# A change to a kernel

A Trainium2 kernel in Tile. Each change is traced through the code before it is run; then its result is given, and at the end why.

## The inputs

From the reference program:

~~~python
D_MODEL = 1024
BATCH = 1
SEQ = 1024
DEPTH = 1
RET_HEADS = 4
RET_HEAD_DIM = 128
RET_WIDTH = RET_HEADS * RET_HEAD_DIM
RET_CHUNK = 128
ROPE_BASE = 10000.0
SGU_GROUPS = 4
SGU_GROUP_DIM = 128
SGU_WIDTH = SGU_GROUPS * SGU_GROUP_DIM
SGU_CHUNK = 128
MIX_WIDTH = RET_WIDTH + SGU_WIDTH
PROJ_WIDTH = 4 * RET_WIDTH + 2 * SGU_WIDTH
D_FF = 2816
CONV_WIDTH = 3
EPS = 1e-6
kernel_name = "hymba_style_retention_sgu_convffn"
_first_inputs = setup_inputs
_narrow_inputs = setup_inputs
_drawn_inputs = setup_inputs
def setup_inputs(seed: int = 0) -> dict:
    key = jax.random.key(seed)
    ks = jax.random.split(key, 16)
    f32 = jnp.float32
    nrm = lambda k, shape, scale: jax.random.normal(k, shape, f32) * scale
    return {
        "x": nrm(ks[0], (BATCH, SEQ, D_MODEL), 1.0),
        "mix_norm_g": 1.0 + nrm(ks[1], (DEPTH, D_MODEL), 0.01),
        "w_in": nrm(ks[2], (DEPTH, D_MODEL, PROJ_WIDTH), D_MODEL ** -0.5),
        "ret_norm_g": 1.0 + nrm(ks[3], (DEPTH, RET_WIDTH), 0.01),
        "sgu_ln_g": 1.0 + nrm(ks[4], (DEPTH, SGU_GROUPS, SGU_GROUP_DIM), 0.01),
        "sgu_ln_b": nrm(ks[5], (DEPTH, SGU_GROUPS, SGU_GROUP_DIM), 0.01),
        "sgu_w_s": nrm(ks[6], (DEPTH, SGU_GROUPS, SGU_CHUNK, SGU_CHUNK), SGU_CHUNK ** -0.5),
        "sgu_b_s": 1.0 + nrm(ks[7], (DEPTH, SGU_GROUPS, SGU_CHUNK), 0.01),
        "w_out": nrm(ks[8], (DEPTH, MIX_WIDTH, D_MODEL), MIX_WIDTH ** -0.5),
        "ffn_norm_g": 1.0 + nrm(ks[9], (DEPTH, D_MODEL), 0.01),
        "w_up": nrm(ks[10], (DEPTH, D_MODEL, 2 * D_FF), D_MODEL ** -0.5),
        "conv_w": nrm(ks[11], (DEPTH, CONV_WIDTH, 2 * D_FF), CONV_WIDTH ** -0.5),
        "conv_b": nrm(ks[12], (DEPTH, 2 * D_FF), 0.01),
        "w_down": nrm(ks[13], (DEPTH, D_FF, D_MODEL), D_FF ** -0.5),
        "final_norm_g": 1.0 + nrm(ks[14], (D_MODEL,), 0.01),
    }
def setup_inputs(seed=0):
    import zlib
    import numpy as np
    out = dict(_first_inputs(seed))
    spreads = {}
    factors = {'mix_norm_g': 5.241,
     'ret_norm_g': 8.0,
     'sgu_ln_g': 8.0,
     'sgu_ln_b': 8.0,
     'sgu_b_s': 8.0,
     'ffn_norm_g': 8.0,
     'conv_b': 8.0,
     'final_norm_g': 5.738}
    for name, (base, spread) in spreads.items():
        noise = np.random.default_rng([zlib.crc32(name.encode()), seed]).standard_normal(out[name].shape)
        drawn = base * np.exp(spread * noise) if base else spread * noise
        out[name] = __import__('jax').numpy.asarray(drawn.astype(out[name].dtype))
    for name, factor in factors.items():
        out[name] = (out[name] * factor).astype(out[name].dtype)
    return out
def setup_inputs(seed=0):
    out = dict(_narrow_inputs(seed))
    wider = {'ret_norm_g': 8.2,
     'sgu_ln_g': 11.4,
     'sgu_ln_b': 10.43,
     'sgu_b_s': 8.06,
     'ffn_norm_g': 5.55,
     'conv_b': 5.52,
     'final_norm_g': 6.42}
    for name, times in wider.items():
        mean = out[name].mean()
        out[name] = (mean + times * (out[name] - mean)).astype(out[name].dtype)
    return out
def setup_inputs(seed=0):
    import zlib
    import numpy as np
    out = dict(_drawn_inputs(seed))
    spreads = {}
    factors = {}
    for name, (base, spread) in spreads.items():
        noise = np.random.default_rng([zlib.crc32(name.encode()), seed]).standard_normal(out[name].shape)
        drawn = base * np.exp(spread * noise) if base else spread * noise
        out[name] = __import__('jax').numpy.asarray(drawn.astype(out[name].dtype))
    for name, factor in factors.items():
        out[name] = (out[name] * factor).astype(out[name].dtype)
    return out
~~~

## The kernel

This version passes the check below. Parts that the changes do not touch are left out, as marked.

~~~python
import math
from contextlib import ExitStack
import numpy as np
import concourse.bass as bass
import concourse.tile as tile
from concourse import mybir
from concourse._compat import with_exitstack
F32 = mybir.dt.float32
F32R = mybir.dt.float32r
AF = mybir.ActivationFunctionType
ALU = mybir.AluOpType
P = 128
D = 1024
S = 1024
KT = D // P
NCH = S // P
NH = 4
NG = 4
FF = 2816
FT = FF // P
HALF = 512
EPS = 1e-6
PAIR = (P, 2, HALF)
CHUNKS = [(0, 6), (6, 12), (12, 18), (18, 22)]
def host_constants():
    f = np.float32
    half = P // 2
    inv = np.power(10000.0, -np.arange(half) / half).astype(f)
    ang = (np.arange(S, dtype=f)[:, None] * inv[None, :]).astype(f)
    cos, sin = np.cos(ang).astype(f), np.sin(ang).astype(f)
    cosT = np.concatenate([cos.T, cos.T], 0)
    sinT = np.concatenate([sin.T, -sin.T], 0)
    lg = np.log(f(1.0) - np.power(f(2.0), f(-5.0) - np.arange(NH, dtype=f))).astype(f)
    pos = np.arange(P, dtype=f)
    diff = pos[None, :] - pos[:, None]
    scale = f(P ** -0.5)
    dm = np.where(diff[None] >= 0, np.exp(lg[:, None, None] * np.maximum(diff, f(0))[None]), f(0)).astype(f)
    maskT = (dm * scale).transpose(1, 0, 2)
    kdec = (np.exp(lg[:, None] * (f(P) - f(1) - pos)[None]).astype(f) * scale).T
    qdec = np.exp(lg[:, None] * (pos + f(1))[None]).astype(f)
    cdec = np.exp(lg * f(P)).astype(f)
    tri = (pos[:, None] <= pos[None, :]).astype(f)
    return {
        "mq": np.ascontiguousarray(np.stack([maskT, np.broadcast_to(qdec[None], (P, NH, P))], 2).astype(f)),
        "rope": np.ascontiguousarray(np.stack([cosT, sinT], 1).astype(f)),
        "kdec": np.ascontiguousarray(kdec.astype(f)),
        "tri": tri,
        "ident": np.eye(P, dtype=f),
        "cdec": [float(c) for c in cdec],
    }
HC = host_constants()
VEC = {"g1": (0, 8), "g2": (8, 8), "gf": (16, 8), "gr": (24, 4), "lng": (28, 4), "kdec": (32, 4), "cw": (36, 132), "cb": (168, 44)}
NVEC = 212
@with_exitstack
def decoder_layer(ctx, tc, io, out):
    nc = tc.nc
    cp = ctx.enter_context(tc.tile_pool(name="cp", bufs=1))
    up = ctx.enter_context(tc.tile_pool(name="up", bufs=38))
    hp = ctx.enter_context(tc.tile_pool(name="hp", bufs=4))
    wp = ctx.enter_context(tc.tile_pool(name="wp", bufs=3))
    sp = ctx.enter_context(tc.tile_pool(name="sp", bufs=2))
    pp = ctx.enter_context(tc.tile_pool(name="pp", bufs=4, space=bass.MemoryType.PSUM))
    dp = ctx.enter_context(tc.tile_pool(name="dp", bufs=1, space=bass.MemoryType.DRAM))
    def U(name, dt=F32, shape=(P, 1024)):
        return up.tile(list(shape), dt, tag="u", name=name)
    def H(name, shape=(P, 512)):
        return hp.tile(list(shape), F32, tag="h", name=name)
    def A(name):
        return pp.tile([P, HALF], F32, tag="acc", name=name, bufs=5)
    def M(name, shape=(P, 512)):
        return pp.tile(list(shape), F32, tag="sm", name=name, bufs=3)
    def W(name):
        return wp.tile([P, 8, P], F32, tag="w", name=name, bufs=4)
    vec = cp.tile([P, NVEC], F32, name="vec")
    ident = cp.tile([P, P], F32, name="ident")
    ones = cp.tile([P, P], F32, name="ones")
    tri = cp.tile([P, P], F32, name="tri")
    epst = cp.tile([P, 1], F32, name="epst")
    mhalf = cp.tile([P, 8], F32, name="mhalf")
    rc1 = cp.tile([P, 8], F32, name="rc1")
    def V(key, j=None):
        o, n = VEC[key]
        return vec[:, o:o + n] if j is None else vec[:, o + j:o + j + 1]
    hs = lambda t, h: t[:, h * HALF:(h + 1) * HALF]
    cut = lambda n: slice(n * P, (n + 1) * P)
    def split_w(src, name, tile=None, eng=None):
        n = src.shape[1]
        if tile:
            wh, wl = tile(name + "h"), tile(name + "l")
        else:
            wh = wp.tile([P, 8, P], F32R, tag="wh", name=name + "h")
            wl = wp.tile([P, 8, P], F32R, tag="wl", name=name + "l")
        nc.scalar.activation(wh[:, :n], src, AF.Copy)
        (eng or nc.vector).tensor_tensor(wl[:, :n], src, wh[:, :n].bitcast(F32), ALU.subtract)
        return wh, wl
    def load_w(src, name, n=KT, tile=None):
        w = W(name)
        nc.sync.dma_start(w[:, :n], src)
        return split_w(w[:, :n], name, tile)
    def split(src, name):
        h, l = U(name + "h", F32R, src.shape), U(name + "l", F32R, src.shape)
        nc.scalar.activation(h, src, AF.Copy)
        nc.vector.tensor_tensor(l, src, h.bitcast(F32), ALU.subtract)
        return h, l
    def mm(ps, w, r):
        wh, wl = w
        n = len(r)
        for k in range(n):
            rh, rl = r[k]
            for t, (a, b) in enumerate(((wh, rh), (wh, rl), (wl, rh))):
                a = a[k] if isinstance(a, list) else a[:, k]
                nc.tensor.matmul(ps, a, b, start=(k == 0 and t == 0), stop=(k == n - 1 and t == 2))
    def product(ps, w, r, start):
        wh, wl = w
        n = len(r)
        todo = [(wh, k, b) for k in range(n) for b in r[k]] + [(wl, k, r[k][0]) for k in range(n)]
        for i, (a, k, b) in enumerate(todo):
            nc.tensor.matmul(ps, a[:, k], b, start=(start and i == 0), stop=(i == 3 * n - 1), skip_group_check=not start)
    def UW(name):
        return U(name, F32, (P, 8, P))
    class Unit:
        def __init__(u, ws, R, name, tile=W, kh=4):
            u.wa, u.wb = ws
            u.kh = kh
            u.a = [u.wa[:, o:o + kh] for o in (0, kh)] if not isinstance(u.wa, list) else u.wa
            u.R, u.name, u.tile = R, name, tile
        def sub(u, o, a, b, op=ALU.subtract, eng=None):
            (eng or nc.vector).tensor_tensor(o, a, b, op)
        def prep(u, src, key, eng=None):
            h, l = split_w(src, u.name + key, eng=eng)
            return [(h[:, o:o + u.kh], l[:, o:o + u.kh]) for o in range(0, src.shape[1], u.kh)]
        def prep_a(u, eng=None):
            u.La = u.prep(u.wa, "a", eng)
        def sums_s(u, eng=None):
            k = u.kh
            u.s = s = u.tile(u.name + "s")[:, :2 * k]
            u.sub(s[:, :k], u.wb[:, :k], u.wb[:, k:], ALU.add, eng)
            u.sub(s[:, k:], s[:, :k], u.a[0], eng=eng)
        def split_s(u):
            u.Ls = u.prep(u.s, "b")
        def prep_s(u):
            u.sums_s()
            u.split_s()
        def sums_t(u, eng=None):
            k = u.kh
            u.t = t = u.tile(u.name + "t")[:, :2 * k]
            u.sub(t[:, k:], u.a[1], u.s[:, k:], eng=eng)
            u.sub(t[:, :k], u.a[0], u.wb[:, :k], eng=eng)
        def split_t(u):
            u.Lt = u.prep(u.t, "c")
        def prep_t(u):
            u.sums_t()
            u.split_t()
        def prep_b(u):
            u.Lb = u.prep(u.wb[:, u.kh:], "d")[0]
        def m1(u, bank=A):
            u.X = bank(u.name + "X")
            product(u.X, u.La[0], u.R["R11"], True)
        def n1(u):
            u.s1 = H(u.name + "p1")
            nc.scalar.activation(u.s1, u.X, AF.Copy)
        def m2(u):
            u.Z = A(u.name + "Z")
            product(u.Z, u.La[1], u.R["R21"], True)
        def n2(u):
            u.ra = U(u.name + "ra")
            u.sub(hs(u.ra, 0), u.Z, u.s1, ALU.add)
        def m5(u):
            u.Y = A(u.name + "Y")
            product(u.Y, u.Ls[0], u.R["T1"], True)
        def n5(u):
            u.s5 = H(u.name + "p5")
            nc.scalar.activation(u.s5, u.Y, AF.Copy)
        def m6(u):
            product(u.X, u.Ls[1], u.R["T2"], False)
        def n6(u):
            u.s6 = H(u.name + "p6")
            nc.scalar.activation(u.s6, u.X, AF.Copy)
        def m3(u):
            product(u.Y, u.Lt[1], u.R["R22"], False)
        def n3(u):
            u.sub(hs(u.ra, 1), u.Y, u.s6, ALU.add)
        def m7(u):
            product(u.X, u.Lt[0], u.R["T3"], False)
        def n7(u):
            u.rb = U(u.name + "rb")
            u.sub(hs(u.rb, 1), u.X, u.s5, ALU.add)
        def m4(u):
            product(u.X, u.Lb, u.R["T4"], False)
        def n4(u):
            nc.scalar.activation(hs(u.rb, 0), u.X, AF.Copy)
        def p(u, i, *k):
            getattr(u, f"m{i}")(*k)
            getattr(u, f"n{i}")()
    def load_pair(srcs, name, tile=W):
        ws = [tile(f"{name}w{j}")[:, :src.shape[1]] for j, src in enumerate(srcs)]
        for w, src in zip(ws, srcs):
            nc.sync.dma_start(w, src)
        return ws
    def finish(u):
        u.prep_s()
        u.p(5)
        u.p(6)
        u.prep_t()
        u.p(3)
        u.p(7)
        u.prep_b()
        u.p(4)
        return u.ra, u.rb
    def unit(srcs, R, name):
        u = Unit(load_pair(srcs, name), R, name)
        u.prep_a()
        u.p(1)
        u.p(2)
        return finish(u)
    def block(R, key, parts):
        R[key] = []
        for j, p in enumerate(parts):
            h, l = split(p, f"{key}{j}")
            R[key] += [(h[:, m], l[:, m]) for m in range(p.shape[1])]
    def sub2(eng, o, a, b):
        for j in range(2):
            eng.tensor_tensor(o[j], a[j], b[j], ALU.subtract)
    def both(us, *names):
        for n in names:
            for u in us:
                u.p(n) if isinstance(n, int) else getattr(u, n)()
# ... lines 228 to 230 left out
    raw = [[U(f"x{half}{j}", F32, PAIR) for j in range(4)] for half in range(2)]
# ... lines 232 to 235 left out
    with tc.manual_schedule(engines={mybir.EngineType.SP}):
        def ldx(half, j):
            nc.sync.dma_start(raw[half][j], io["xT"][:, 2 * j:2 * j + 2, half * HALF:(half + 1) * HALF])
# ... lines 239 to 253 left out
    R = {k: [] for k in ("R11", "R21", "T1", "T2", "R22", "T3", "T4")}
    def hi_lo(key, t, j=None):
        h, l = [U(f"{key}{len(R[key])}{i}", F32R, PAIR) for i in "hl"]
        if j is None:
            nc.scalar.activation(h, t, AF.Copy)
            nc.vector.tensor_tensor(l, t, h.bitcast(F32), ALU.subtract)
        else:
            for m in range(2):
                nc.scalar.activation(h[:, m], t[:, m], AF.Identity, scale=V("g1", 2 * j + m))
            for m in range(2):
                nc.vector.scalar_tensor_tensor(l[:, m], t[:, m], V("g1", 2 * j + m), h[:, m].bitcast(F32), ALU.mult, ALU.subtract)
        R[key] += [(h[:, m], l[:, m]) for m in range(2)]
    def gain(t, j, pool):
        for m in range(2):
            if pool:
                nc.gpsimd.tensor_scalar(t[:, m], t[:, m], V("g1", 2 * j + m), None, ALU.mult)
            else:
                nc.scalar.activation(t[:, m], t[:, m], AF.Identity, scale=V("g1", 2 * j + m))
    a0, b0 = us = [Unit([wk, wq], R, "A0"), Unit([wv, wg], R, "B0", UW)]
    g0 = Unit([wsv, None], R, "G0")
    def split_a(u, j):
        h, l = split_w(u.a[j], f"{u.name}a{j}")
        u.La += [(h, l)]
    def sub(o, a, b):
        nc.vector.tensor_tensor(o, a, b, ALU.subtract)
    xn = []
    ss1 = sp.tile([P, 8], F32, tag="ss", name="ss1")
    def load_xn(a, b):
        for n in range(a, b):
            xn.append(U(f"xn{n}"))
            nc.sync.dma_start(xn[n], io["xN"][:, n])
    def squares(a, b):
        for n in range(a, b):
            nc.scalar.activation(xn[n], xn[n], AF.Square, accum_out=ss1[:, n:n + 1])
    with tc.manual_schedule(engines={mybir.EngineType.PE, mybir.EngineType.DVE, mybir.EngineType.Activation}):
# ... lines 289 to 373 left out
    def rstd_columns(ss, width, name):
        n = ss.shape[1]
        ms = sp.tile([P, 8], F32, tag="ms", name=name + "ms")
        nc.vector.tensor_scalar(ms[:, :n], ss, 1.0 / width, EPS, ALU.mult, ALU.add)
        rc = sp.tile([P, 8], F32, tag="rc", name=name + "rc")
        nc.gpsimd.tensor_tensor(rc[:, :n], ms[:, :n], mhalf[:, :n], ALU.pow)
        return rc
# ... lines 381 to 385 left out
    for half in range(2):
        ps = M(f"r1bc{half}")
# ... lines 388 to 391 left out
    mixd = dp.tile([P, 8, S], F32, name="mixd")
    chunks = lambda t: t.rearrange("p (n c) -> p n c", c=P)
    def rotate(t, b):
        nc.vector.tensor_tensor(b[0:64], t[64:128], rope[1][64:128], ALU.mult)
        nc.vector.tensor_tensor(b[64:128], t[0:64], rope[1][0:64], ALU.mult)
        nc.vector.tensor_tensor(t, t, rope[0], ALU.mult)
        nc.gpsimd.tensor_tensor(t, t, b, ALU.add)
    def small4(name, f, n=4):
        ps = M(name, (P, 4, P))
        for j in range(n):
            f(ps[:, j], j)
        return ps
    def mixed(half):
        cols = slice(half * HALF, (half + 1) * HALF)
        rows = [(0, 2), (4, 6), (2, 3), (6, 7)]
        ld = [U(f"mr{half}{a}", F32, (P, b - a, HALF)) for a, b in rows]
        for t, (a, b) in zip(ld, rows):
            nc.sync.dma_start(t, mixd[:, a:b, cols])
        res = []
        for t, (a, b) in zip(ld, rows):
            hi, lo = split(t, f"mx{half}{a}")
            res += [(hi[:, m], lo[:, m]) for m in range(b - a)]
        return res
    MIX = [0, 1, 4, 5, 2, 6, 3, 7]
    for h in range(NH):
        hc = sp.tile([P, 4, P], F32, tag="hc", name=f"hc{h}")
# ... lines 418 to 422 left out
        for half in range(2):
            pk = small4(f"pk{h}{half}", lambda o, j: nc.tensor.transpose(o, kT[:, cut(half * 4 + j)], ident))
            nc.scalar.activation(kn[:, half * 4:half * 4 + 4], pk, AF.Identity, scale=V("kdec", h))
        for half in range(2):
# ... lines 427 to 433 left out
        for half in range(2):
# ... lines 435 to 445 left out
        ss = sp.tile([P, 8], F32, tag="ss", name=f"oss{h}")
        def attend(n):
            def f(o, j):
                nc.tensor.matmul(o, sT[:, n + j], v[:, n + j], start=True, stop=(n + j == 0))
                if n + j:
                    nc.tensor.matmul(o, qd[:, n + j], st[:, n + j - 1], start=False, stop=True)
            return f
        pos = [small4(f"po{h}{half}", attend(half * 4)) for half in range(2)]
        for half, po in enumerate(pos):
# ... lines 455 to 461 left out
            nc.vector.scalar_tensor_tensor(hs(sg, half), pt.rearrange("p a b -> p (a b)"), V("gr", h), hs(sg, half), ALU.mult, ALU.mult)
# ... lines 463 to 465 left out
        ws, cb = hc[:, 2], hc[:, 3]
        nc.sync.dma_start(ws, io["wsT"][:, g])
        nc.gpsimd.tensor_tensor(ws, ws, tri, ALU.mult)
        lb = sp.tile([P, P], F32, tag="lb", name=f"lb{g}", bufs=1)
# ... lines 470 to 472 left out
        nc.tensor.matmul(pc, lb, ws, start=True, stop=True)
# ... lines 474 to 487 left out
        bst = sp.tile([P, 8, 6], F32, tag="bst", name=f"bst{g}")
        mv = sp.tile([P, 8, 2], F32, tag="mv", name=f"mv{g}")
# ... lines 490 to 500 left out
        for half in range(2):
# ... lines 502 to 506 left out
    class Norm:
        def __init__(u, parts, name):
            u.parts, u.name, u.n = parts, name, parts[0].shape[1]
        def columns(u):
            nb = u.n // P
            pc = M(u.name + "pc", (P, nb))
            for j in range(nb):
                for i, t in enumerate(u.parts):
                    nc.tensor.matmul(pc[:, j:j + 1], t[:, cut(j)], ones[:, :1], start=(i == 0), stop=(i == len(u.parts) - 1))
            rc = sp.tile([P, 8], F32, tag="rc", name=u.name + "rc")
            nc.scalar.activation(rc[:, :nb], pc, AF.Sqrt, scale=1.0 / D, bias=epst)
            nc.vector.reciprocal(rc[:, :nb], rc[:, :nb])
            u.dg = H(u.name + "dg")[:, :u.n].rearrange("p (a b) -> p a b", b=P)
            nc.vector.tensor_tensor(u.dg, ident.unsqueeze(1).to_broadcast([P, nb, P]), rc[:, :nb].unsqueeze(2).to_broadcast([P, nb, P]), ALU.mult)
        def spread(u):
            u.rs = M(u.name)[:, :u.n]
            nc.tensor.matmul(u.rs, ones, u.dg, start=True, stop=True)
            return u.rs
    x2d = dp.tile([P, 8, S], F32, name="x2d")
    direct.append(split(u, "mx7"))
    for half in range(2):
        mx[half] += [tuple(hs(t, half) for t in d) for d in direct]
    R = {}
# ... lines 530 to 532 left out
    KEEP = (0, 1, 4, 5, 6, 7)
    ORDER = [6, 7, 4, 5, 2, 3]
    Ur = lambda name: U(name, F32R, (P, 8, P))
    class Out:
        def __init__(u, th, n):
            u.th, u.n, u.cols = th, n, slice(th * HALF, (th + 1) * HALF)
            u.w = wo.pop(n) if n in wo else load_w(io["w_out"][:, n], f"wo{th}{n}", tile=Ur if th == 0 and n in KEEP[2:] else None)
            if th == 0 and n in KEEP:
                wo[n] = u.w
            if n % 2 == 0:
                t = U(f"xr{th}{n}", F32, PAIR)
                nc.sync.dma_start(t, io["xT"][:, n:n + 2, u.cols])
                xr[th][n // 2] = t
        def product(u):
            u.ps = A(f"po{u.th}{u.n}")
            mm(u.ps, [[t[:, k] for k in MIX] for t in u.w], mx[u.th])
        def residual(u):
            u.y = xr[u.th][u.n // 2][:, u.n % 2]
            nc.vector.tensor_tensor(u.y, u.ps, u.y, ALU.add)
            if u.n % 2:
                nc.sync.dma_start(x2d[:, u.n - 1:u.n + 1, u.cols], xr[u.th][u.n // 2])
        def square(u):
            u.sq = sqs[u.th] if u.n == 0 else H(f"xq{u.th}{u.n}")
            nc.scalar.activation(u.sq, u.y, AF.Square)
        def add(u):
            if u.n:
                nc.vector.tensor_tensor(sqs[u.th], sqs[u.th], u.sq, ALU.add)
        def all(u):
            for f in (u.product, u.residual, u.square, u.add):
                f()
    def prescaled(th):
        return [U(f"nx{th}{j}", F32, PAIR) for j in range(4)]
    def prescale(nx, th, n):
        nc.scalar.activation(nx[n // 2][:, n % 2], xr[th][n // 2][:, n % 2], AF.Identity, scale=V("g2", n))
    def scale(eng, t, rs):
        eng.tensor_tensor(t, t, rs.unsqueeze(1).to_broadcast(list(PAIR)), ALU.mult)
    for th, n in [(0, 0), (0, 1), (1, 0), (1, 1)]:
# ... lines 570 to 575 left out
    with tc.manual_schedule(engines={mybir.EngineType.PE}):
        Out(1, ORDER[0]).all()
        nr = Norm([sqs[0]], "r20")
        nr.columns()
        Out(1, ORDER[1]).all()
        rs = nr.spread()
# ... lines 582 to 602 left out
    with tc.manual_schedule(engines={mybir.EngineType.PE, mybir.EngineType.DVE}):
        u0.p(1)
        u0.p(2)
        nr = Norm([sqs[1]], "r21")
        nr.columns()
        u1.p(1)
        rs = nr.spread()
# ... lines 610 to 638 left out
    gd = dp.tile([P, FT, S], F32, name="gd")
    def taps(r, i):
        t = U(f"cv{i}")
        nc.scalar.activation(t, r, AF.Identity, scale=V("cw", 88 + i), bias=V("cb", i))
        nc.vector.scalar_tensor_tensor(t[:, 1:], r[:, :S - 1], V("cw", 44 + i), t[:, 1:], ALU.mult, ALU.add)
        nc.vector.scalar_tensor_tensor(t[:, 2:], r[:, :S - 2], V("cw", i), t[:, 2:], ALU.mult, ALU.add)
        return t
    BLOCKS = ["R11", "R21", "T1", "T2", "R22", "T3", "T4"]
    class Chunk:
        def __init__(u, lo):
            u.lo, u.R = lo, {}
            u.raw = [[U(f"gr{lo}{th}{f}", F32, PAIR) for f in range(2)] for th in range(2)]
            u.rest = [U(f"ge{lo}{th}", F32, PAIR) for th in range(2)]
        def load(u, th):
            cols = slice(th * HALF, (th + 1) * HALF)
            for f in range(2):
                k = u.lo + 3 * f
                nc.sync.dma_start(u.raw[th][f], gd[:, k:k + 2, cols])
                nc.sync.dma_start(u.rest[th][:, f], gd[:, k + 2, cols])
        def parts(u, th, f):
            return u.raw[th][f], u.rest[th][:, f]
        def sub(u, o, a, b):
            for x, y, z in zip(u.parts(*o), u.parts(*a), u.parts(*b)):
                nc.gpsimd.tensor_tensor(x, y, z, ALU.subtract)
        def split(u, key, th, f):
            h, l, e = [U(f"g{u.lo}{key}{i}", F32R, PAIR) for i in "hle"]
            for x, hx, lx in zip(u.parts(th, f), (h, e[:, 0]), (l, e[:, 1])):
                nc.scalar.activation(hx, x, AF.Copy)
                nc.vector.tensor_tensor(lx, x, hx.bitcast(F32), ALU.subtract)
            u.R[key] = [(h[:, 0], l[:, 0]), (h[:, 1], l[:, 1]), (e[:, 0], e[:, 1])]
        def block(u, i):
            s = {2: ((0, 0), (1, 0), (0, 0)), 3: ((0, 0), (1, 1), (0, 0)), 5: ((1, 0), (1, 1), (1, 0)), 6: ((0, 1), (0, 1), (0, 0))}
            if i in s:
                u.sub(*s[i])
            u.split(BLOCKS[i], *[(0, 0), (0, 1), (0, 0), (0, 0), (1, 1), (1, 0), (0, 1)][i])
    td = dp.tile([P, 2, 3, S], F32, name="td")
    def sums(k):
        a, b = [U(f"ts{k}{i}", F32, (P, 2, HALF)) for i in range(2)]
        nc.sync.dma_start(a, gd[:, k].rearrange("p (a b) -> p a b", b=HALF))
        nc.sync.dma_start(b, gd[:, 3 + k].rearrange("p (a b) -> p a b", b=HALF))
        for o, x, y in ((a[:, 0], a[:, 1], a[:, 0]), (a[:, 1], b[:, 1], a[:, 1]), (b[:, 1], b[:, 1], a[:, 0]), (b[:, 0], b[:, 0], b[:, 1])):
            nc.gpsimd.tensor_tensor(o, x, y, ALU.subtract)
        for j, t in enumerate((a, b)):
            nc.sync.dma_start(td[:, j, k].rearrange("p (a b) -> p a b", b=HALF), t)
    class Stored:
        def __init__(u):
            u.R, u.t = {}, {}
        def load(u, i):
            src, k, half = [(gd, 0, 0), (gd, 3, 0), (td[:, 0], 0, 0), (td[:, 1], 0, 1), (gd, 3, 1), (td[:, 0], 0, 1), (td[:, 1], 0, 0)][i]
            l, e = u.t[i] = [U(f"g0{i}{x}", F32R, PAIR) for x in "le"]
            cols = slice(half * HALF, half * HALF + HALF)
            nc.sync.dma_start(l.bitcast(F32), src[:, k:k + 2, cols])
            nc.sync.dma_start(e.bitcast(F32)[:, 1], src[:, k + 2, cols])
        def block(u, i):
            l, e = u.t[i]
            h = U(f"g0{i}h", F32R, PAIR)
            for hx, lx in ((h, l), (e[:, 0], e[:, 1])):
                x = lx.bitcast(F32)
                nc.scalar.activation(hx, x, AF.Copy)
                nc.vector.tensor_tensor(lx, x, hx.bitcast(F32), ALU.subtract)
            u.R[BLOCKS[i]] = [(h[:, 0], l[:, 0]), (h[:, 1], l[:, 1]), (e[:, 0], e[:, 1])]
    class Down(Unit):
        def __init__(u, c, n):
            u.c, u.n = c, n
            lo = CHUNKS[c][0]
            name = f"d{c}{n}"
            super().__init__(load_pair([io["w_down"][:, j, lo:lo + 6] for j in (n, n + 1)], name), chunk[c].R, name, W, 3)
            u.prep_a()
        def acc(u, i, half, src, eng=None):
            o = hs(x2[u.n + i], half)
            (eng or nc.vector).tensor_tensor(o, src, o, ALU.add)
        def copy(u, key, src):
            t = H(u.name + key)
            nc.scalar.activation(t, src, AF.Copy)
            return t
        def n1(u):
            u.acc(0, 0, u.copy("p1", u.X), nc.gpsimd)
        def n2(u):
            u.acc(0, 0, u.Z)
        def n5(u):
            u.acc(1, 1, u.copy("p5", u.Y), nc.gpsimd)
        def n6(u):
            u.acc(0, 1, u.copy("p6", u.X), nc.gpsimd)
        def n3(u):
            u.acc(0, 1, u.Y)
        def n7(u):
            u.acc(1, 1, u.X)
        def n4(u):
            u.acc(1, 0, u.X)
    x2 = [None] * 8
    chunk = [None] * len(CHUNKS)
    def pair(u, ahead):
        ahead(0)
        u.p(1)
        ahead(1)
        u.p(2)
        u.sums_s(nc.gpsimd if isinstance(u, Down) else None)
        u.split_s()
        ahead(2)
        u.p(5)
        ahead(3)
        u.p(6)
        u.sums_t()
        u.split_t()
        ahead(4)
        u.p(3)
        u.prep_b()
        ahead(5)
        u.p(7)
        ahead(6)
        u.p(4)
    def conv(ra, rb, i):
        a = taps(ra, i)
        nc.scalar.activation(a, a, AF.Silu)
        b = taps(rb, FT + i)
        (nc.gpsimd if i < 2 else nc.vector).tensor_tensor(a, a, b, ALU.mult)
        nc.sync.dma_start(gd[:, i], a)
    class Up(Unit):
        def __init__(u, i):
            u.i = i
            super().__init__(load_pair([io["w_up"][:, j] for j in (i, FT + i)], f"u{i}"), R, f"u{i}")
            u.prep_a()
    def start(c):
        chunk[c] = Chunk(CHUNKS[c][0])
        for th in range(2):
            chunk[c].load(th)
    def load_x2(n):
        for j in range(n, n + 2):
            x2[j] = U(f"x2{j}")
            nc.sync.dma_start(x2[j], x2d[:, j])
    def last_chunk():
        lo, hi = CHUNKS[-1]
        gs = [[], []]
        for th in range(2):
            for f in range(2):
                l, h = [U(f"g{i}{th}{f}", F32R, PAIR) for i in "lh"]
                x = l.bitcast(F32)
                nc.sync.dma_start(x, gd[:, lo + 2 * f:lo + 2 * f + 2, th * HALF:(th + 1) * HALF])
                nc.scalar.activation(h, x, AF.Copy)
                nc.vector.tensor_tensor(l, x, h.bitcast(F32), ALU.subtract)
                gs[th] += [(h[:, m], l[:, m]) for m in range(2)]
        return gs
    for i, (ra, rb) in enumerate(early):
        conv(ra, rb, i)
    conv(*finish(u2), 2)
    for i in range(3, FT - 1):
        conv(*unit([io["w_up"][:, i], io["w_up"][:, FT + i]], R, f"u{i}"), i)
        if 9 <= i < 12:
            sums(i - 9)
    todo = [(-1, 6)] + [(c, n) for c in range(3) for n in range(0, 8, 2)]
    chunk[0], gs = Stored(), None
    cur = Up(FT - 1)
    for j in range(2):
        chunk[0].load(j)
    for k, (c, n) in enumerate(todo):
        edge = n == 6 and c < 2
        if edge and c >= 0:
            start(c + 1)
        nxt = None
        def ahead(j):
            nonlocal nxt, gs
            if c < 0:
                if 1 <= j < 6:
                    chunk[0].load(j + 1)
                if j:
                    chunk[0].block(j - 1)
            elif edge:
                chunk[c + 1].block(j)
            if j == 5 and k + 1 < len(todo):
                nxt = Down(*todo[k + 1])
            if j == 6 and k < 4:
                load_x2(todo[k + 1][1])
            if j == 0 and k + 1 == len(todo):
                gs = last_chunk()
        pair(cur, ahead)
        if c < 0:
            chunk[0].block(6)
            conv(cur.ra, cur.rb, FT - 1)
        cur = nxt
    lo, hi = CHUNKS[3]
    nk = hi - lo
    ws = []
    for n in range(8):
        w = W(f"wd{n}")
        nc.sync.dma_start(w[:, :nk], io["w_down"][:, n, lo:hi])
        wr = U(f"wdr{n}", F32R, (P, 2, nk, P))
        nc.scalar.activation(wr[:, 0], w[:, :nk], AF.Copy)
        nc.vector.tensor_tensor(wr[:, 1], w[:, :nk], wr[:, 0].bitcast(F32), ALU.subtract)
        ws.append((wr[:, 0], wr[:, 1]))
    class Block:
        def __init__(u, b0, nb):
            u.blk, u.nb, u.q = slice(b0, b0 + nb), nb, 1024 // nb
            u.key = b0
            u.sq = H(f"sq3{b0}")[:, :nb]
            u.ys, u.last = [], None
        def tile(u, n):
            ps = A(f"pd{n}{u.key}")[:, :u.nb]
            th, o = divmod(u.blk.start, HALF)
            mm(ps, ws[n], [(a[:, o:o + u.nb], b[:, o:o + u.nb]) for a, b in gs[th]])
            if n % u.q == 0:
                u.ys.append(U(f"y{u.key}{n}", F32, (P, u.q, u.nb)))
            y = x2[n][:, u.blk]
            nc.vector.tensor_tensor(y, ps, y, ALU.add)
            u.add()
            u.last = u.sq if n == 0 else H(f"x3q{u.key}{n}")[:, :u.nb]
            nc.scalar.activation(u.last, y, AF.Square)
            nc.scalar.activation(u.ys[-1][:, n % u.q], y, AF.Identity, scale=V("gf", n))
        def add(u):
            if u.last not in (None, u.sq):
                nc.vector.tensor_tensor(u.sq, u.sq, u.last, ALU.add)
        def norm(u):
            u.nr = Norm([u.sq, u.last], f"r3{u.key}")
            u.nr.columns()
        def store(u, m, a=0, b=None):
            b = b or u.q
            y = u.ys[m][:, a:b]
            nc.vector.tensor_tensor(y, y, u.nr.rs.unsqueeze(1).to_broadcast([P, b - a, u.nb]), ALU.mult)
            nc.sync.dma_start(out[:, m * u.q + a:m * u.q + b, u.blk], y)
    with tc.manual_schedule(engines={mybir.EngineType.PE, mybir.EngineType.DVE, mybir.EngineType.Activation}):
        prev = None
        for b0, nb in ((0, 512), (512, 256), (768, 256)):
            u = Block(b0, nb)
            for n in range(8):
                u.tile(n)
                if prev:
                    todo = prev.todo
                    for f in todo.pop(n, []):
                        f()
            u.todo = {2: [u.norm], 4: [lambda u=u: u.nr.spread()]}
            for m in range(len(u.ys)):
                u.todo[4 + m] = u.todo.get(4 + m, []) + [lambda u=u, m=m: u.store(m)]
            prev = u
        prev.nr = Norm([u.sq, u.last], f"r3{u.key}")
        prev.nr.columns()
        prev.nr.spread()
        for m in range(2):
            for h in (0, 2):
                prev.store(m, h, h + 2)
def kernel(**inputs):
    import concourse.bacc as bacc
    from concourse.bass_utils import run_bass_kernel_spmd
    a = {k: np.asarray(v) for k, v in inputs.items()}
    c = np.ascontiguousarray
    def cols(w, kt):
        j = w.shape[1] // P
        return c(w.reshape(kt, P, j, P).transpose(1, 2, 0, 3))
    def per_part(v):
        return v.reshape(-1, P).T
    x = a["x"][0]
    vec = np.concatenate([
        per_part(a["mix_norm_g"][0]), per_part(a["ffn_norm_g"][0]), per_part(a["final_norm_g"]),
        per_part(a["ret_norm_g"][0]), per_part(a["sgu_ln_g"][0]), HC["kdec"],
        per_part(a["conv_w"][0]), per_part(a["conv_b"][0])], axis=1)
    arrays = {
        "xT": c(x.T.reshape(KT, P, S).transpose(1, 0, 2)),
        "xN": c(x.reshape(NCH, P, D).transpose(1, 0, 2)),
        "w_in": cols(a["w_in"][0], KT),
        "w_out": cols(a["w_out"][0], KT),
        "w_up": cols(a["w_up"][0], KT),
        "w_down": cols(a["w_down"][0], FT),
        "vec": c(vec),
        "wsT": c(a["sgu_w_s"][0].transpose(2, 0, 1)),
        "lnb": c(a["sgu_ln_b"][0]),
        "bs": c(a["sgu_b_s"][0]),
        **{k: HC[k] for k in ("rope", "mq", "tri", "ident")},
    }
    nc = bacc.Bacc("TRN2", target_bir_lowering=False, num_devices=1)
    io = {k: nc.dram_tensor(f"in_{k}", v.shape, F32, kind="ExternalInput").ap() for k, v in arrays.items()}
    out = nc.dram_tensor("out_0", (P, KT, S), F32, kind="ExternalOutput").ap()
    with tile.TileContext(nc, schedule_with_timeline_sim=True) as tc:
        decoder_layer(tc, io, out)
    r = run_bass_kernel_spmd(nc, [{f"in_{k}": v for k, v in arrays.items()}], core_ids=[0])
    o = r.results[0]["out_0"]
    return c(o.transpose(2, 1, 0).reshape(1, S, D))
~~~

## The check

Each version is built for the chip and then run in the instruction-level simulator with its race detector on. The run must end, and the outputs must be finite and agree with the reference within bounds. A version can fail by a data race, a semaphore race, a deadlock, NaN or inf, wrong values, a read of memory that it has not written, or a refusal by the build. The simulator fills memory that was never written with NaN and refuses most reads of bytes that still belong to an earlier tile. Tile gives a tile its slot at its first write; tiles of one tag take their slots in the order in which the code first writes them, while other ready work may be reordered; a deadlock over slots is found when the kernel is built.

## Change 1, to the kernel above

~~~diff
--- before.py
+++ after.py
@@ -21,7 +21,8 @@
 HALF = 512
 EPS = 1e-6
 PAIR = (P, 2, HALF)
-CHUNKS = [(0, 6), (6, 12), (12, 18), (18, 22)]
+KH = FT // 2
+NB = 4 * KH
 def host_constants():
     f = np.float32
     half = P // 2
@@ -636,103 +637,103 @@
     block(R, "T4", r21)
     both(us, "prep_b", 4)
     early = [(u.ra, u.rb) for u in us]
-    gd = dp.tile([P, FT, S], F32, name="gd")
+    BLK = {k: i for i, k in enumerate(("R11", "R21", "R22", "T1", "T3", "T4", "T2"))}
+    gb = dp.tile([P, 7, KH, HALF], F32, name="gb")
+    sd = dp.tile([P, 2, NB, P], F32, name="sd")
+    halves = lambda t: t.rearrange("p (a b) -> p a b", b=HALF)
     def taps(r, i):
         t = U(f"cv{i}")
         nc.scalar.activation(t, r, AF.Identity, scale=V("cw", 88 + i), bias=V("cb", i))
         nc.vector.scalar_tensor_tensor(t[:, 1:], r[:, :S - 1], V("cw", 44 + i), t[:, 1:], ALU.mult, ALU.add)
         nc.vector.scalar_tensor_tensor(t[:, 2:], r[:, :S - 2], V("cw", i), t[:, 2:], ALU.mult, ALU.add)
         return t
-    BLOCKS = ["R11", "R21", "T1", "T2", "R22", "T3", "T4"]
-    class Chunk:
-        def __init__(u, lo):
-            u.lo, u.R = lo, {}
-            u.raw = [[U(f"gr{lo}{th}{f}", F32, PAIR) for f in range(2)] for th in range(2)]
-            u.rest = [U(f"ge{lo}{th}", F32, PAIR) for th in range(2)]
-        def load(u, th):
-            cols = slice(th * HALF, (th + 1) * HALF)
-            for f in range(2):
-                k = u.lo + 3 * f
-                nc.sync.dma_start(u.raw[th][f], gd[:, k:k + 2, cols])
-                nc.sync.dma_start(u.rest[th][:, f], gd[:, k + 2, cols])
-        def parts(u, th, f):
-            return u.raw[th][f], u.rest[th][:, f]
-        def sub(u, o, a, b):
-            for x, y, z in zip(u.parts(*o), u.parts(*a), u.parts(*b)):
-                nc.gpsimd.tensor_tensor(x, y, z, ALU.subtract)
-        def split(u, key, th, f):
-            h, l, e = [U(f"g{u.lo}{key}{i}", F32R, PAIR) for i in "hle"]
-            for x, hx, lx in zip(u.parts(th, f), (h, e[:, 0]), (l, e[:, 1])):
-                nc.scalar.activation(hx, x, AF.Copy)
-                nc.vector.tensor_tensor(lx, x, hx.bitcast(F32), ALU.subtract)
-            u.R[key] = [(h[:, 0], l[:, 0]), (h[:, 1], l[:, 1]), (e[:, 0], e[:, 1])]
-        def block(u, i):
-            s = {2: ((0, 0), (1, 0), (0, 0)), 3: ((0, 0), (1, 1), (0, 0)), 5: ((1, 0), (1, 1), (1, 0)), 6: ((0, 1), (0, 1), (0, 0))}
-            if i in s:
-                u.sub(*s[i])
-            u.split(BLOCKS[i], *[(0, 0), (0, 1), (0, 0), (0, 0), (1, 1), (1, 0), (0, 1)][i])
-    td = dp.tile([P, 2, 3, S], F32, name="td")
-    def sums(k):
-        a, b = [U(f"ts{k}{i}", F32, (P, 2, HALF)) for i in range(2)]
-        nc.sync.dma_start(a, gd[:, k].rearrange("p (a b) -> p a b", b=HALF))
-        nc.sync.dma_start(b, gd[:, 3 + k].rearrange("p (a b) -> p a b", b=HALF))
-        for o, x, y in ((a[:, 0], a[:, 1], a[:, 0]), (a[:, 1], b[:, 1], a[:, 1]), (b[:, 1], b[:, 1], a[:, 0]), (b[:, 0], b[:, 0], b[:, 1])):
-            nc.gpsimd.tensor_tensor(o, x, y, ALU.subtract)
-        for j, t in enumerate((a, b)):
-            nc.sync.dma_start(td[:, j, k].rearrange("p (a b) -> p a b", b=HALF), t)
-    class Stored:
-        def __init__(u):
-            u.R, u.t = {}, {}
-        def load(u, i):
-            src, k, half = [(gd, 0, 0), (gd, 3, 0), (td[:, 0], 0, 0), (td[:, 1], 0, 1), (gd, 3, 1), (td[:, 0], 0, 1), (td[:, 1], 0, 0)][i]
-            l, e = u.t[i] = [U(f"g0{i}{x}", F32R, PAIR) for x in "le"]
-            cols = slice(half * HALF, half * HALF + HALF)
-            nc.sync.dma_start(l.bitcast(F32), src[:, k:k + 2, cols])
-            nc.sync.dma_start(e.bitcast(F32)[:, 1], src[:, k + 2, cols])
-        def block(u, i):
-            l, e = u.t[i]
-            h = U(f"g0{i}h", F32R, PAIR)
-            for hx, lx in ((h, l), (e[:, 0], e[:, 1])):
-                x = lx.bitcast(F32)
-                nc.scalar.activation(hx, x, AF.Copy)
-                nc.vector.tensor_tensor(lx, x, hx.bitcast(F32), ALU.subtract)
-            u.R[BLOCKS[i]] = [(h[:, 0], l[:, 0]), (h[:, 1], l[:, 1]), (e[:, 0], e[:, 1])]
-    class Down(Unit):
-        def __init__(u, c, n):
-            u.c, u.n = c, n
-            lo = CHUNKS[c][0]
-            name = f"d{c}{n}"
-            super().__init__(load_pair([io["w_down"][:, j, lo:lo + 6] for j in (n, n + 1)], name), chunk[c].R, name, W, 3)
+    g = {}
+    def conv(ra, rb, i):
+        a = taps(ra, i)
+        nc.scalar.activation(a, a, AF.Silu)
+        b = taps(rb, FT + i)
+        (nc.gpsimd if i < 2 else nc.vector).tensor_tensor(a, a, b, ALU.mult)
+        g[i] = halves(a)
+    def blocks_of(j):
+        e, o = g.pop(2 * j), g.pop(2 * j + 1)
+        nc.sync.dma_start(gb[:, 0, j], e[:, 0])
+        nc.sync.dma_start(gb[:, 1:3, j], o)
+        for x, y, z in ((e[:, 0], e[:, 1], e[:, 0]), (e[:, 1], o[:, 1], e[:, 1]), (o[:, 1], o[:, 1], e[:, 0]), (o[:, 0], o[:, 0], o[:, 1])):
+            nc.gpsimd.tensor_tensor(x, y, z, ALU.subtract)
+        nc.sync.dma_start(gb[:, 3:5, j], e)
+        nc.sync.dma_start(gb[:, 5:7, j], o)
+    class Up(Unit):
+        def __init__(u, i):
+            u.i = i
+            super().__init__(load_pair([io["w_up"][:, j] for j in (i, FT + i)], f"u{i}"), R, f"u{i}")
             u.prep_a()
-        def acc(u, i, half, src, eng=None):
-            o = hs(x2[u.n + i], half)
-            (eng or nc.vector).tensor_tensor(o, src, o, ALU.add)
-        def copy(u, key, src):
-            t = H(u.name + key)
-            nc.scalar.activation(t, src, AF.Copy)
-            return t
-        def n1(u):
-            u.acc(0, 0, u.copy("p1", u.X), nc.gpsimd)
-        def n2(u):
-            u.acc(0, 0, u.Z)
-        def n5(u):
-            u.acc(1, 1, u.copy("p5", u.Y), nc.gpsimd)
-        def n6(u):
-            u.acc(0, 1, u.copy("p6", u.X), nc.gpsimd)
-        def n3(u):
-            u.acc(0, 1, u.Y)
-        def n7(u):
-            u.acc(1, 1, u.X)
-        def n4(u):
-            u.acc(1, 0, u.X)
+    KEY = {1: "R11", 2: "R21", 5: "T1", 6: "T2", 7: "T3", 4: "T4", 3: "R22"}
+    SEQ = [2, 1, 5, 6, 7, 4, 3]
+    wd = io["w_down"]
+    SRC = {1: (wd[:, 0, 0],), 2: (wd[:, 0, 1],), 4: (wd[:, 1, 1],), 5: (wd[:, 1, 0], wd[:, 1, 1]),
+           6: (sd[:, 0], wd[:, 0, 0]), 7: (wd[:, 0, 0], wd[:, 1, 0]), 3: (wd[:, 0, 1], sd[:, 1])}
+    act = {i: [] for i in SEQ}
+    wts = {i: [] for i in SEQ}
+    def load_act(i, j):
+        n = min(2, KH - 2 * j)
+        src = gb[:, BLK[KEY[i]], 2 * j:2 * j + n]
+        if n == 2:
+            h, l = [U(f"g{i}{j}{x}", F32R, PAIR) for x in "hl"]
+        else:
+            e = U(f"g{i}{j}e", F32R, PAIR)
+            h, l = e[:, :1], e[:, 1:]
+        x = l.bitcast(F32)
+        nc.sync.dma_start(x, src)
+        nc.scalar.activation(h, x, AF.Copy)
+        nc.vector.tensor_tensor(l, x, h.bitcast(F32), ALU.subtract)
+        act[i] += [(h[:, m], l[:, m]) for m in range(n)]
+    def last_act(i, x):
+        e = U(f"g{i}e", F32R, PAIR)
+        nc.scalar.activation(e[:, 0], x, AF.Copy)
+        nc.vector.tensor_tensor(e[:, 1], x, e[:, 0].bitcast(F32), ALU.subtract)
+        act[i].append((e[:, 0], e[:, 1]))
+    def load_wt(i, t):
+        lo, n = 8 * t, min(8, NB - 8 * t)
+        raw = []
+        for m, src in enumerate(SRC[i]):
+            raw.append(W(f"wd{i}{t}{m}")[:, :n])
+            nc.sync.dma_start(raw[-1], src[:, lo:lo + n])
+        w = raw[0]
+        if len(raw) == 2:
+            nc.vector.tensor_tensor(w, w, raw[1], ALU.add if i == 5 else ALU.subtract)
+            if i in (5, 6):
+                nc.sync.dma_start(sd[:, i - 5, lo:lo + n], w)
+        big = t % 2 == 0 or i == 3
+        h, l = split_w(w, f"wd{i}{t}", tile=(lambda name: U(name, F32R, (P, 8, P))) if big else None)
+        wts[i] += [(h[:, m], l[:, m]) for m in range(n)]
     x2 = [None] * 8
-    chunk = [None] * len(CHUNKS)
+    def load_x2(n):
+        x2[n] = U(f"x2{n}")
+        nc.sync.dma_start(x2[n], x2d[:, n])
+    def down(ps, i, p, start, ks, stop, cols=slice(0, HALF)):
+        first = start
+        todo = [(k, s) for k in ks for s in range(2)] + [(k, 2) for k in ks]
+        for n, (k, s) in enumerate(todo):
+            w, r = wts[i][p * KH + k], act[i][k]
+            nc.tensor.matmul(ps, w[s // 2], r[s % 2][:, cols], start=first, stop=stop and n == len(todo) - 1, skip_group_check=True)
+            first = False
+    def acc(n, half, ps):
+        o = hs(x2[n], half)
+        nc.vector.tensor_tensor(o, ps, o, ALU.add)
+    PREP = {2: [(load_act, j) for j in range(5)]}
+    for i in SEQ[1:]:
+        PREP[i] = [f for j in range(6) for f in ((load_act, j), (load_wt, j))]
+        if i == 1:
+            PREP[i] = [f for f in PREP[i] if f != (load_act, 5)]
+    def prep(i, n):
+        for f, j in PREP[i][:n]:
+            f(i, j)
+        PREP[i] = PREP[i][n:]
     def pair(u, ahead):
-        ahead(0)
         u.p(1)
         ahead(1)
         u.p(2)
-        u.sums_s(nc.gpsimd if isinstance(u, Down) else None)
+        u.sums_s()
         u.split_s()
         ahead(2)
         u.p(5)
@@ -747,133 +748,108 @@
         u.p(7)
         ahead(6)
         u.p(4)
-    def conv(ra, rb, i):
-        a = taps(ra, i)
-        nc.scalar.activation(a, a, AF.Silu)
-        b = taps(rb, FT + i)
-        (nc.gpsimd if i < 2 else nc.vector).tensor_tensor(a, a, b, ALU.mult)
-        nc.sync.dma_start(gd[:, i], a)
-    class Up(Unit):
-        def __init__(u, i):
-            u.i = i
-            super().__init__(load_pair([io["w_up"][:, j] for j in (i, FT + i)], f"u{i}"), R, f"u{i}")
-            u.prep_a()
-    def start(c):
-        chunk[c] = Chunk(CHUNKS[c][0])
-        for th in range(2):
-            chunk[c].load(th)
-    def load_x2(n):
-        for j in range(n, n + 2):
-            x2[j] = U(f"x2{j}")
-            nc.sync.dma_start(x2[j], x2d[:, j])
-    def last_chunk():
-        lo, hi = CHUNKS[-1]
-        gs = [[], []]
-        for th in range(2):
-            for f in range(2):
-                l, h = [U(f"g{i}{th}{f}", F32R, PAIR) for i in "lh"]
-                x = l.bitcast(F32)
-                nc.sync.dma_start(x, gd[:, lo + 2 * f:lo + 2 * f + 2, th * HALF:(th + 1) * HALF])
-                nc.scalar.activation(h, x, AF.Copy)
-                nc.vector.tensor_tensor(l, x, h.bitcast(F32), ALU.subtract)
-                gs[th] += [(h[:, m], l[:, m]) for m in range(2)]
-        return gs
     for i, (ra, rb) in enumerate(early):
         conv(ra, rb, i)
+    blocks_of(0)
     conv(*finish(u2), 2)
     for i in range(3, FT - 1):
         conv(*unit([io["w_up"][:, i], io["w_up"][:, FT + i]], R, f"u{i}"), i)
-        if 9 <= i < 12:
-            sums(i - 9)
-    todo = [(-1, 6)] + [(c, n) for c in range(3) for n in range(0, 8, 2)]
-    chunk[0], gs = Stored(), None
-    cur = Up(FT - 1)
-    for j in range(2):
-        chunk[0].load(j)
-    for k, (c, n) in enumerate(todo):
-        edge = n == 6 and c < 2
-        if edge and c >= 0:
-            start(c + 1)
-        nxt = None
-        def ahead(j):
-            nonlocal nxt, gs
-            if c < 0:
-                if 1 <= j < 6:
-                    chunk[0].load(j + 1)
-                if j:
-                    chunk[0].block(j - 1)
-            elif edge:
-                chunk[c + 1].block(j)
-            if j == 5 and k + 1 < len(todo):
-                nxt = Down(*todo[k + 1])
-            if j == 6 and k < 4:
-                load_x2(todo[k + 1][1])
-            if j == 0 and k + 1 == len(todo):
-                gs = last_chunk()
-        pair(cur, ahead)
-        if c < 0:
-            chunk[0].block(6)
-            conv(cur.ra, cur.rb, FT - 1)
-        cur = nxt
-    lo, hi = CHUNKS[3]
-    nk = hi - lo
-    ws = []
-    for n in range(8):
-        w = W(f"wd{n}")
-        nc.sync.dma_start(w[:, :nk], io["w_down"][:, n, lo:hi])
-        wr = U(f"wdr{n}", F32R, (P, 2, nk, P))
-        nc.scalar.activation(wr[:, 0], w[:, :nk], AF.Copy)
-        nc.vector.tensor_tensor(wr[:, 1], w[:, :nk], wr[:, 0].bitcast(F32), ALU.subtract)
-        ws.append((wr[:, 0], wr[:, 1]))
+        if i % 2:
+            blocks_of(i // 2)
+    last = Up(FT - 1)
+    def ahead(j):
+        if j in (1, 2, 3, 4, 5):
+            prep(2, 1)
+        if j == 4:
+            load_wt(2, 0)
+        if j == 5:
+            load_wt(2, 1)
+        if j == 6:
+            prep(1, 1)
+    pair(last, ahead)
+    load_wt(2, 2)
+    prep(1, 1)
+    load_x2(0)
+    load_x2(2)
+    conv(last.ra, last.rb, FT - 1)
+    e, o = g[FT - 2], g[FT - 1]
+    last_act(2, o[:, 0])
+    for t in range(3, 6):
+        load_wt(2, t)
+    last1 = U("g1e", F32R, PAIR)
+    nc.scalar.activation(last1[:, 0], e[:, 0], AF.Copy)
+    nc.vector.tensor_tensor(last1[:, 1], e[:, 0], last1[:, 0].bitcast(F32), ALU.subtract)
+    blocks_of(KH - 1)
+    X = [None] * 4
+    with tc.manual_schedule(engines={mybir.EngineType.PE}):
+        Z = [M(f"dZ{p}") for p in range(3)] + [A("dZ3")]
+        for p in range(4):
+            down(Z[p], 2, p, True, range(KH - 1), False)
+            prep(1, 1)
+        for p in range(4):
+            down(Z[p], 2, p, False, [KH - 1], True)
+            if p:
+                load_x2(2 * p + 2) if p < 3 else None
+            acc(2 * p, 0, Z[p])
+        prep(1, 20)
+        act[1].append((last1[:, 0], last1[:, 1]))
+        for i, nxt in zip(SEQ[1:-1], SEQ[2:]):
+            for p in range(4):
+                prep(nxt, 3)
+                if i in (1, 6, 7, 4):
+                    if i == 1:
+                        X[p] = A(f"dX{p}")
+                        load_x2(2 * p + 1)
+                    ps = X[p]
+                else:
+                    ps = M(f"dY{i}{p}")
+                down(ps, i, p, i in (1, 5), range(KH), True)
+                for n, half in {1: [(0, 0)], 5: [(0, 1), (1, 1)], 6: [(0, 1)], 7: [(1, 1)], 4: [(1, 0)]}[i]:
+                    acc(2 * p + n, half, ps)
+    sq = U("sq3")
     class Block:
         def __init__(u, b0, nb):
-            u.blk, u.nb, u.q = slice(b0, b0 + nb), nb, 1024 // nb
-            u.key = b0
-            u.sq = H(f"sq3{b0}")[:, :nb]
-            u.ys, u.last = [], None
-        def tile(u, n):
-            ps = A(f"pd{n}{u.key}")[:, :u.nb]
-            th, o = divmod(u.blk.start, HALF)
-            mm(ps, ws[n], [(a[:, o:o + u.nb], b[:, o:o + u.nb]) for a, b in gs[th]])
-            if n % u.q == 0:
-                u.ys.append(U(f"y{u.key}{n}", F32, (P, u.q, u.nb)))
+            u.blk, u.nb, u.key, u.n, u.t = slice(b0, b0 + nb), nb, b0, 0, None
+        def square(u, n, add=True):
+            u.t = H(f"x3q{u.key}{n}")[:, :u.nb] if u.n else sq[:, u.blk]
+            nc.scalar.activation(u.t, x2[n][:, u.blk], AF.Square)
+            if add and u.n:
+                nc.vector.tensor_tensor(sq[:, u.blk], sq[:, u.blk], u.t, ALU.add)
+            u.n += 1
+        def norm(u, last=False):
+            u.nr = Norm([sq[:, u.blk]] + [u.t] * last, f"r3{u.key}")
+            u.nr.columns()
+        def store(u, n):
             y = x2[n][:, u.blk]
-            nc.vector.tensor_tensor(y, ps, y, ALU.add)
-            u.add()
-            u.last = u.sq if n == 0 else H(f"x3q{u.key}{n}")[:, :u.nb]
-            nc.scalar.activation(u.last, y, AF.Square)
-            nc.scalar.activation(u.ys[-1][:, n % u.q], y, AF.Identity, scale=V("gf", n))
-        def add(u):
-            if u.last not in (None, u.sq):
-                nc.vector.tensor_tensor(u.sq, u.sq, u.last, ALU.add)
-        def norm(u):
-            u.nr = Norm([u.sq, u.last], f"r3{u.key}")
-            u.nr.columns()
-        def store(u, m, a=0, b=None):
-            b = b or u.q
-            y = u.ys[m][:, a:b]
-            nc.vector.tensor_tensor(y, y, u.nr.rs.unsqueeze(1).to_broadcast([P, b - a, u.nb]), ALU.mult)
-            nc.sync.dma_start(out[:, m * u.q + a:m * u.q + b, u.blk], y)
+            nc.vector.scalar_tensor_tensor(y, y, V("gf", n), u.nr.rs, ALU.mult, ALU.mult)
+            nc.sync.dma_start(out[:, n, u.blk], y)
     with tc.manual_schedule(engines={mybir.EngineType.PE, mybir.EngineType.DVE, mybir.EngineType.Activation}):
-        prev = None
-        for b0, nb in ((0, 512), (512, 256), (768, 256)):
-            u = Block(b0, nb)
-            for n in range(8):
-                u.tile(n)
-                if prev:
-                    todo = prev.todo
-                    for f in todo.pop(n, []):
-                        f()
-            u.todo = {2: [u.norm], 4: [lambda u=u: u.nr.spread()]}
-            for m in range(len(u.ys)):
-                u.todo[4 + m] = u.todo.get(4 + m, []) + [lambda u=u, m=m: u.store(m)]
-            prev = u
-        prev.nr = Norm([u.sq, u.last], f"r3{u.key}")
-        prev.nr.columns()
-        prev.nr.spread()
-        for m in range(2):
-            for h in (0, 2):
-                prev.store(m, h, h + 2)
+        ba, bb, bc = Block(0, HALF), Block(HALF, 256), Block(HALF + 256, 256)
+        todo = [lambda n=n: ba.square(n) for n in range(8)]
+        todo += [lambda n=n: bb.square(n) for n in (1, 3, 5, 7)]
+        todo += [ba.norm, lambda: ba.nr.spread()]
+        todo += [lambda n=n: ba.store(n) for n in range(8)]
+        todo += [lambda n=n: bc.square(n) for n in (1, 3, 5, 7)]
+        for s, b in enumerate((bb, bc)):
+            for p in range(4):
+                ps = A(f"dQ{s}{p}")[:, :256]
+                down(ps, 3, p, True, range(KH), True, slice(s * 256, s * 256 + 256))
+                y = x2[2 * p][:, b.blk]
+                nc.vector.tensor_tensor(y, ps, y, ALU.add)
+                b.square(2 * p, 4 * s + p < 7)
+                if s and p == 1:
+                    bb.norm()
+                if s and p == 2:
+                    bb.nr.spread()
+                    for n in range(0, 8):
+                        bb.store(n)
+                k = 4 * s + p
+                for f in todo[len(todo) * k // 7:len(todo) * (k + 1) // 7]:
+                    f()
+        bc.norm(True)
+        bc.nr.spread()
+        for n in range(8):
+            bc.store(n)
 def kernel(**inputs):
     import concourse.bacc as bacc
     from concourse.bass_utils import run_bass_kernel_spmd
@@ -895,7 +871,7 @@
         "w_in": cols(a["w_in"][0], KT),
         "w_out": cols(a["w_out"][0], KT),
         "w_up": cols(a["w_up"][0], KT),
-        "w_down": cols(a["w_down"][0], FT),
+        "w_down": c(cols(a["w_down"][0], FT).reshape(P, 4, 2, FT // 2, 2, P).transpose(0, 2, 4, 1, 3, 5).reshape(P, 2, 2, NB, P)),
         "vec": c(vec),
         "wsT": c(a["sgu_w_s"][0].transpose(2, 0, 1)),
         "lnb": c(a["sgu_ln_b"][0]),
~~~

### Trace

1. The diff in order.
 - Constants: `CHUNKS` goes; `KH = 11`, `NB = 44`.
 - DRAM tiles: `gd`, `td` become `gb` [P,7,11,512] and `sd` [P,2,44,P].
 - `conv` keeps its result in `g[i]` (tag `u`); `blocks_of` stores seven blocks and forms the T sums in place.
 - `Chunk`, `Stored`, `Down` go; `load_act`, `last_act`, `load_wt`, `down`, `acc`, `PREP`, `prep` arrive (tags `u`, `w`, `wh`, `wl`).
 - Schedule: `pair` loses `ahead(0)`; stages 2, 1, 5, 6, 7, 4 run on banks Z (3 `sm`, 1 `acc`), X (4 `acc`) and dY (`sm`).
 - Tail: stage 3 runs on `dQ` tiles of 256 columns; `Block` squares x2, normalises it and stores it in place.
 - Host: `w_down` is reshaped to (P,2,2,44,P).

2. Host layout. `cols` gives (P,8,22,P). Reshape (P,4,2,11,2,P) reads n=2p+r and k=2m+q; the transpose gives (P,r,q,p,m,P). `wd[:, r, q]` therefore has index p*11+m, which is `wts[i][p * KH + k]`. Even k belongs to e and odd k to o.

3. Do the blocks match `BLK`? Before any change, `gb[:,0]` gets e0 (R11) and `gb[:,1:3]` gets o0,o1 (R21,R22). Then e0=e1-e0=T1, e1=o1-e1=T3, o1=o1-T1=T2, o0=o0-T2=T4. The stores put T1,T3 at 3,4 and T4,T2 at 5,6, as in the dictionary. The in-place writes of e0, o1 and o0 each follow a DMA read of the same bytes, and Tile orders that WAR pair; no DMA reads e1 before its write.

4. Algebra. With A=wd, S1=A21+A22 (`sd[0]`), S2=S1-A11 (`sd[1]`), S3=A11-A21, S4=A12-S2.
 - Stage 2 puts P2 and stage 1 puts P1 in (0,0).
 - Stage 5 goes to (0,1) and (1,1).
 - X after 6 is P1+P6, to (0,1). After 7 it adds P7, to (1,1). After 4 it adds A22·(B21-T2), which is -P4, to (1,0).
 - Stage 3 adds S4·B22 to (0,1).
 All four outputs are complete Winograd sums. `down` takes (h,h), (h,l), (l,h), the same three products as `product`.

5. List lengths. `PREP[2]` has five entries, spent in `ahead(1..5)`, giving k 0..9; `last_act` appends k=10. `load_act(2,4)` reads k=8,9, which `blocks_of(8)` and `blocks_of(9)` wrote at i=17,19. `PREP[1]` has 11 entries: one in `ahead(6)`, one after it, four in the Z loop, the rest by `prep(1, 20)`; `last1` is then k=10. Later stages have 12 entries, three per p. For j=5, n=1 and `e[:, :1]`, `e[:, 1:]` are each [P,1,512]. Weights: 8·5+4=44. `last_act` and `last1` precede `blocks_of(10)`, so they read the original values.

6. Is x2 loaded before `acc`? x2[0], x2[2] load before the Z loops. In the second loop p=1 loads x2[4] and p=2 loads x2[6] ahead of `acc(4)` and `acc(6)`. Stage 1 loads 1,3,5,7, before stage 5 uses them. Closed.

7. PSUM. X0..X3 plus `dZ3` take the five `acc` slots; Z0..Z2 take the three `sm`. Can the split Z group lose bits? Each Z is alone in its bank, and nothing else starts there between `start=True` and k=10. X likewise keeps its bank through 1, 6, 7, 4. The Trainium skill's PSUM page says a matmul without `first_mm` adds where the bit is set and that VectorE accesses leave the bits alone, so the sums stand. PE against the DVE reads on X is a tile dependency Tile orders, at bank level.

8. Tag `u`, 38 slots, while Up(21) runs. R holds 7·4=28 and g[20] one. Allocations: 2 at ahead(1), ra, 2, 2, 4 at ahead(4), 2, rb, 2 at ahead(6): 16 in all. Each product frees four R slots: by ahead(4) 11 are asked for, against 9+16. No product waits for a tile behind it. Earlier units hold one even `g` plus ra, rb and taps, inside the ten spare slots.

9. Stages. One stage holds 10+1 activation tiles and 6 big weight tiles, 17. At stages 2 and 1: 17+17+4 x2 = 38, exactly the pool. Is a cycle possible? g[20], g[21] leave after `blocks_of(10)`, and stage-2 tiles leave with `down`, which needs only tiles already allocated. For stages 5 onward 17+8=25 leaves 13, and 17 new tiles come: weight tiles t=0 and t=2 of the current stage free four during it. Even without those, the next stage's loads wait only on the current `down`, which does not need them. Stage 3 asks 12+11=23; with 8 x2 and `sq3` that is 32 once stage 4 is gone.

10. Tags `wh`/`wl`, 3 slots; a stage uses t=1,3,5. In Up(21) `load_wt(2, 1)` follows `prep_b` and takes a slot freed by p(6); t=3 and t=5 take those freed by p(7) and p(4). `load_wt(1, 1)` needs `wt(2,1)`, `wt(2,3)` or `wt(2,5)` released; `wt(2,3)` (indices 24..31) is last read by the first Z loop at p=2. That loop needs nothing in `wh` written later, so it only waits. In later stages t=1 leaves after p=1, t=3 after p=2 (22..32), t=5 after p=3. Tag `w`: at ahead(4) wa is already dead after `sums_t`, so the fifth raw tile finds a slot while wb lives until `prep_b`. Two-source weights take 2 of 4 slots.

11. DRAM order. `sd[:, 0]` is written slice by slice by `load_wt(5, t)` and read by `load_wt(6, t)` over the same range; `sd[:, 1]` likewise from 6 to 3. `gb` k=10 is written before any `load_act(i, 5)`. Both are tracked tiles, and the Trainium skill's DMA page makes the completion semaphore the ordering, which Tile emits.

12. Tail. `todo` has 26 entries, cut at 0,3,7,11,14,18,22,26. Ba squares finish in k=2, bb odd squares in k=2..3, ba norm and spread in k=3, ba stores in k=4..5, bc odd squares in k=6. Bb norm at k=5 finds all eight squares. For bc, the first square (n=0, k=4) writes `sq` directly; the last, k=7, is not added but goes in as `u.t` in `norm(True)`. Nothing is lost or counted twice. Half 0 is final after stage 4, odd rows of half 1 after stage 7.

13. Operands. `store` reads x2 and `vec` in SBUF and one PSUM tensor `rs`, which VectorE allows. `blocks_of` on gpsimd uses only SBUF. H tiles: each `x3q` dies at its add, and `dg` lives until spread, under four. The `sm` tag holds ba's `rs` while bb's `pc` and `rs` come: three, with `pc` released after Sqrt. No removed name (`CHUNKS`, `gd`, `td`, `BLOCKS`) is used in printed lines; the hidden ones precede the definitions of `gd`, `td` and `BLOCKS`.

14. Precision: the Winograd level is the same with the same splits, now over all 22 tiles; growth should be modest, though the bound is not printed. The riskiest new access is the `u` pool filled to 38 at stages 2 and 1, closed by `down` depending only on tiles allocated before it. The forecast is that the version passes.

Verdict before the run: it passes the check (chance of passing: 83 in 100).

### Result

The version passed the check.

## Why change 1 passed

A near version deadlocked:

~~~text
DeadlockException: Deadlock detected!
Tile r3512dg_7971 (needed by I-7972, InstTensorTensor from kernel.py::521) is waiting for a slot of tag 'h' of pool 'hp' (bufs=4); all of that tag's slots are held by x3q5120_7720, x3q5126_7872, x3q7680_7916, x3q7682_7961.
If the tiles on a line above must be live at the same time, raise bufs= for their tag or give some of them another tag.
  line 885, in kernel: with tile.TileContext(nc, schedule_with_timeline_sim=True) as tc:
~~~

From that version to this one:

~~~diff
--- before.py
+++ after.py
@@ -807,17 +807,16 @@
                 for n, half in {1: [(0, 0)], 5: [(0, 1), (1, 1)], 6: [(0, 1)], 7: [(1, 1)], 4: [(1, 0)]}[i]:
                     acc(2 * p + n, half, ps)
+    sq = U("sq3")
     class Block:
         def __init__(u, b0, nb):
-            u.blk, u.nb, u.key, u.parts = slice(b0, b0 + nb), nb, b0, []
-        def square(u, n):
-            t = H(f"x3q{u.key}{n}")[:, :u.nb]
-            nc.scalar.activation(t, x2[n][:, u.blk], AF.Square)
-            u.parts.append(t)
-            if len(u.parts) == 3:
-                s, t, _ = u.parts
-                nc.vector.tensor_tensor(s, s, t, ALU.add)
-                del u.parts[1]
-        def norm(u):
-            u.nr = Norm(u.parts, f"r3{u.key}")
+            u.blk, u.nb, u.key, u.n, u.t = slice(b0, b0 + nb), nb, b0, 0, None
+        def square(u, n, add=True):
+            u.t = H(f"x3q{u.key}{n}")[:, :u.nb] if u.n else sq[:, u.blk]
+            nc.scalar.activation(u.t, x2[n][:, u.blk], AF.Square)
+            if add and u.n:
+                nc.vector.tensor_tensor(sq[:, u.blk], sq[:, u.blk], u.t, ALU.add)
+            u.n += 1
+        def norm(u, last=False):
+            u.nr = Norm([sq[:, u.blk]] + [u.t] * last, f"r3{u.key}")
             u.nr.columns()
         def store(u, n):
@@ -828,8 +827,8 @@
         ba, bb, bc = Block(0, HALF), Block(HALF, 256), Block(HALF + 256, 256)
         todo = [lambda n=n: ba.square(n) for n in range(8)]
+        todo += [lambda n=n: bb.square(n) for n in (1, 3, 5, 7)]
         todo += [ba.norm, lambda: ba.nr.spread()]
         todo += [lambda n=n: ba.store(n) for n in range(8)]
-        todo += [lambda n=n, b=b: b.square(n) for b in (bb, bc) for n in (1, 3, 5, 7)]
-        steps = 8
+        todo += [lambda n=n: bc.square(n) for n in (1, 3, 5, 7)]
         for s, b in enumerate((bb, bc)):
             for p in range(4):
@@ -838,5 +837,5 @@
                 y = x2[2 * p][:, b.blk]
                 nc.vector.tensor_tensor(y, ps, y, ALU.add)
-                b.square(2 * p)
+                b.square(2 * p, 4 * s + p < 7)
                 if s and p == 1:
                     bb.norm()
@@ -848,5 +847,5 @@
                 for f in todo[len(todo) * k // 7:len(todo) * (k + 1) // 7]:
                     f()
-        bc.norm()
+        bc.norm(True)
         bc.nr.spread()
         for n in range(8):
~~~

The place that failed in the near version is tag `h` (`hp`, `bufs=4`) in the final loop, where PE, DVE and Activation keep code order.

In the near version each `Block` kept squares in `parts`. The odd squares of `bb` stood at positions 18 to 21 of 26 in `todo`, so they ran at k=5, after the `bb.norm()` call of that step. At that call `bb` had only its even squares and held `x3q5120` and `x3q5126`; `bc` held `x3q7680` and `x3q7682`. All four still had later readers: the additions in `square`. `r3512dg` is written on DVE ahead of those additions, so it needed a fifth slot that only instructions behind it could free. The message names exactly these tiles. By the code, that norm would also have missed the odd rows; not run.

The passing version sums into `sq = U("sq3")` in tag `u`, and each further square, except the last of `bc`, is added into `sq[:, u.blk]` at once. The `bb` odd squares move to positions 8 to 11, so they end at k=3. At k=5 no `x3q` tile has a reader behind `dg`. The rule, a slot frees only after its tile's last accessor, comes from the message and the code's order.

On a chip. No chip run of this version is shown, and a pass in the simulator leaves that open.

The trace in hindsight. The forecast was right. Steps 12 and 13 decided it: all eight `bb` squares precede its norm, and `h` stays under four.

Step 9 is false: "17+17+4 x2 = 38, exactly the pool". Before `prep(1, 20)`, stage 1 has 11 tiles, so the sum is 17+11+4 = 32. The count does reach 38 at stage 1, p=3: 17+17+8, less the four of t=0 and t=2. Step 9's "17 new tiles come" does not hold for stage 4, whose successor asks 23: at its p=3 the demand is 13+23+8 = 44, so the last loads wait for a `down` that does not need them. Step 14 repeats "filled to 38 at stages 2 and 1".

Step 13's "each `x3q` dies at its add" misses `x3q7686`, which is never added and is read by the norm.

Step 8's 28 R slots rest partly on left-out lines; step 14's precision was a guess. The pass settles slots and accuracy in the simulator.

To carry over. When partial sums are kept in a small tag under a manual schedule, count at each new allocation the tiles that still have a reader behind it on the same engine or behind work that needs it. Also work out which slice of a deferred work list runs before the call that consumes its results.
